# Hybrid convolution and attention layer with a Strassen-style gated feed-forward

A Trainium2 kernel in Tile, and a series of changes to it. Each change is traced through the code, then its result is given.

The kernel normalises 512 tokens, projects them, runs a 31-tap convolution beside eight-head attention with forget gates, merges both branches through sigmoid gates, and adds a gated feed-forward. Most matmuls take fp32 operands split into rounded `hi` and remainder `lo` parts, accumulated in PSUM in three passes. The feed-forward walks 77 products in `seq`: seven Winograd products for each of eleven column blocks. Step n resumes norm generators by `tokens`, runs the conversions of `todo[n]`, issues the weight load that `after` names for `seq[n + 2]`, and calls `one(n)`. Weight quarters and activation operands share 22 `f4` slots, converted weights rotate through three slots each of `raw`, `whi` and `wlo`, and dependencies on tiles and slots order the engines.

## The kernel

This version passes the check below.

~~~python
from contextlib import ExitStack, contextmanager
import concourse.bass as bass
import concourse.tile as tile
from concourse import mybir
from concourse._compat import with_exitstack
from concourse.masks import make_causal_mask, make_identity, make_upper_triangular
F32 = mybir.dt.float32
F32R = mybir.dt.float32r
BF16 = mybir.dt.bfloat16
AF = mybir.ActivationFunctionType
ALU = mybir.AluOpType
AX = mybir.AxisListType
P = 128
S = 512
NT = S // P
D = 1024
KT = D // P
CC = 512
NJ = CC // P
CW = 31
H = 8
HD = 64
AW = H * HD
DFF = 2816
NF = DFF // P
EPS = 1e-6
NEG = -1e30
A1, A2, Q0, K0, V0, GA0, GB0 = 0, 512, 1024, 1536, 2048, 2568, 3592
@with_exitstack
def hybrid_layer(ctx, tc, x, g_mix, w_in, b_forget, w_dw, b_dw, g_ln, b_ln, w_conv_out,
                 g_q, g_k, w_attn_out, w_out, g_ffn, w_ffn_in, w_ffn_out, out):
    nc = tc.nc
    A, G = nc.scalar, nc.gpsimd
    x, out = x[0], out[0]
    w_in, w_conv_out, w_attn_out = w_in[0], w_conv_out[0], w_attn_out[0]
    w_out, w_ffn_in, w_ffn_out = w_out[0], w_ffn_in[0], w_ffn_out[0]
    keep = ctx.enter_context(tc.tile_pool(name="keep", bufs=1))
    wp = ctx.enter_context(tc.tile_pool(name="wp", bufs=2))
    big = ctx.enter_context(tc.tile_pool(name="big", bufs=1))
    sm = ctx.enter_context(tc.tile_pool(name="sm", bufs=4))
    ps = ctx.enter_context(tc.tile_pool(name="ps", bufs=4, space=bass.MemoryType.PSUM))
    side = tc.alloc_tile_pool(name="side", bufs=1, side="right", reuse_waits="tile")
    ctx.enter_context(tc.manual_schedule())
    def acc(n=512):
        return ps.tile([P, n], F32, tag="acc", name="acc")
    def mx(n=512):
        return ps.tile([P, n], F32, tag="mx", name="mx")
    def slot(dt=F32, name="s2"):
        return big.tile([P, 542], dt, tag="s2", bufs=26, name=name)
    def g8(dt=F32, name="g8"):
        return side.tile([P, 4, 512], dt, tag="g8", bufs=5, name=name)
    def x4(dt=F32, name="x4"):
        return big.tile([P, D], dt, tag="x4", bufs=4, name=name)
    def wk(dt=F32, name="wk"):
        return big.tile([P, 512], dt, tag="wk", bufs=4, name=name)
    def split(hi, lo, src):
        A.copy(hi, src)
        V.tensor_tensor(lo, src, hi.bitcast(F32), op=ALU.subtract)
    class Line:
        now = 0
        threads = []
        pe = ve = 0.0
        margin = 1000
        filler = None
        @classmethod
        def pe_adds(cls, ns):
            cls.pe += ns
            while cls.filler and cls.ve <= cls.pe - cls.margin:
                ve = cls.ve
                if next(cls.filler, True):
                    cls.filler = None
                cls.ve += min(ve - cls.pe, 0)
        @classmethod
        def ve_adds(cls, ns):
            cls.ve = max(cls.ve, cls.pe) + ns
        @classmethod
        def spawn(cls, gen, delay=0, order=0):
            th = [cls.now + delay, gen, order]
            cls.threads.append(th)
            return th
        @classmethod
        def step(cls, th):
            try:
                th[0] = cls.now + next(th[1])
            except StopIteration:
                cls.threads.remove(th)
        @classmethod
        def tick(cls):
            cls.now += 1
            for th in sorted(cls.threads, key=lambda th: th[2]):
                while th in cls.threads and th[0] <= cls.now:
                    cls.step(th)
        @classmethod
        def join(cls, *ths):
            for th in ths:
                while th in cls.threads:
                    cls.pe = max(cls.pe, cls.ve)
                    cls.step(th)
    class Clocked:
        def __init__(self, engine, adds):
            self.engine, self.adds = engine, adds
        def __getattr__(self, name):
            f = getattr(self.engine, name)
            def call(out, *args, **kw):
                n = 1
                for d in out.shape[1:]:
                    n *= d
                self.adds(name, n, args)
                return f(out, *args, **kw)
            return call
    def v_adds(name, n, args):
        if name in ("tensor_reduce", "bn_stats"):
            n = 512
        Line.ve_adds((66 + n * (8 if name == "reciprocal" else 1)) / 0.96 + 20)
    def t_adds(name, n, args):
        if name == "transpose":
            Line.pe_adds(56 if args[0].dtype == F32R else 107)
        else:
            Line.pe_adds(max(n / 2.4, 107) if args[0].dtype == F32R else n / 0.6)
    V, T = Clocked(nc.vector, v_adds), Clocked(nc.tensor, t_adds)
    plan = []
    def add_group(w, kt, nk, c0, n, pair=None):
        first = len(plan)
        for k0 in range(0, kt, nk):
            plan.append(dict(w=w, k0=k0, nk=nk, c0=c0, n=n, pair=pair))
        return range(first, len(plan))
    ga1 = [add_group(w_in, KT, 4, A1 + j * P, P, A2 + j * P) for j in range(2)]
    ga2 = add_group(w_in, KT, 2, A1 + 256, 256, A2 + 256)
    gq = add_group(w_in, KT, 2, Q0, 512)
    gk = add_group(w_in, KT, 2, K0, 512)
    gv = [add_group(w_in, KT, 4, V0 + 256, 256 + H), add_group(w_in, KT, 4, V0, 256)]
    order_g = ((1, 0), (1, 1), (0, 0), (0, 1))
    gg = [add_group(w_in, KT, 2, (GA0, GB0)[wh] + g * 512, 512) for wh, g in order_g]
    gya = [add_group(w_attn_out, 4, 2, g * 512, 512) for g in range(2)]
    gyc = [add_group(w_conv_out, 4, 2, g * 512, 512) for g in range(2)]
    go = [add_group(w_out, KT, 2, c * 512, 512) for c in range(2)]
    RAW = 3
    by_dma = range(ga2[0], len(plan))
    loaded, ready = [], []
    def halves(d):
        return [(0, d["c0"])] + ([(d["n"], d["pair"])] if d["pair"] is not None else [])
    def w_rows(d, c0):
        rows = d["w"][d["k0"] * P:(d["k0"] + d["nk"]) * P, :].rearrange("(k p) c -> p k c", p=P)
        return rows[:, :, c0:c0 + d["n"]]
    def load(i):
        while len(loaded) <= min(i, len(plan) - 1):
            d = plan[len(loaded)]
            n = d["n"]
            cols = n * (1 if d["pair"] is None else 2)
            raw = wp.tile([P, d["nk"], cols], F32, tag="raw", bufs=RAW, name="wraw")
            for at, c0 in halves(d):
                nc.sync.dma_start(raw[:, :, at:at + n], w_rows(d, c0))
            loaded.append(raw)
    def prepare(i):
        while len(ready) <= min(i, len(plan) - 1):
            load(len(ready))
            raw = loaded[len(ready)]
            loaded[len(ready)] = None
            hi = wp.tile(list(raw.shape), F32R, tag="whi", bufs=3, name="whi")
            lo = wp.tile(list(raw.shape), F32R, tag="wlo", bufs=3, name="wlo")
            A.copy(hi, raw)
            if len(ready) in by_dma:
                d = plan[len(ready)]
                A.activation(lo, raw, AF.Copy, scale=-1.0)
                for at, c0 in halves(d):
                    G.dma_start(lo[:, :, at:at + d["n"]], w_rows(d, c0), accum_op=ALU.add)
            else:
                V.tensor_tensor(lo, raw, hi.bitcast(F32), op=ALU.subtract)
            ready.append((hi, lo))
    def chunk(i):
        prepare(i + 2)
        load(i + 2 + RAW)
        d = plan[i]
        return ready[i][0], ready[i][1], d["k0"], d["nk"]
    def mm3(o, l_hi, l_lo, r_hi, r_lo, first, last):
        T.matmul(o, l_hi, r_hi, start=first, stop=False)
        T.matmul(o, l_hi, r_lo, start=False, stop=False)
        T.matmul(o, l_lo, r_hi, start=False, stop=last)
    def t_block(o, ch, col, r_of, k_end, passes=(0, 1, 2), by_k=True):
        hi, lo, k0, nk = ch
        if by_k and passes == (0, 1, 2):
            order = [(kk, p) for kk in range(nk) for p in passes]
        else:
            order = [(kk, p) for p in passes for kk in range(nk)]
        for kk, p in order:
            T.matmul(o, (hi, hi, lo)[p][:, kk, col:col + P], r_of(k0 + kk)[p == 1],
                     start=k0 + kk == 0 and p == 0, stop=k0 + kk == k_end and p == 2)
    def t_group(group, cols, r_of, done, before=None):
        bank = [acc() for _ in cols]
        k_end = plan[group[-1]]["k0"] + plan[group[-1]]["nk"] - 1
        for i in group:
            ch = chunk(i)
            if before:
                before(i)
            for s, col in enumerate(cols):
                t_block(bank[s], ch, col, r_of, k_end)
                if i == group[-1]:
                    done(s, bank)
                Line.tick()
    def n_group(group, l_of, done, tail=1, accs=acc):
        n = plan[group[0]]["n"]
        bank = [accs(n) for _ in range(NT)]
        k_end = plan[group[-1]]["k0"] + plan[group[-1]]["nk"] - 1
        def one(ch, t):
            hi, lo, k0, nk = ch
            for kk in range(nk):
                l_hi, l_lo = l_of(k0 + kk, t)
                mm3(bank[t], l_hi, l_lo, hi[:, kk, :], lo[:, kk, :], k0 + kk == 0, k0 + kk == k_end)
        body, last = group[:len(group) - tail], group[len(group) - tail:]
        for i in body:
            ch = chunk(i)
            for t in range(NT):
                one(ch, t)
                Line.tick()
        prepare(last[0] + 2)
        load(last[0] + 2 + RAW)
        chs = [ready[i] + (plan[i]["k0"], plan[i]["nk"]) for i in last]
        todo = [(t, ch) for t in range(NT) for ch in chs]
        for t, ch in todo:
            one(ch, t)
            if t == NT - 1 and (tail == 1 or ch is not chs[-1]):
                prepare(last[0] + 3 + [c is ch for c in chs].index(True))
            if ch is chs[-1]:
                done(t, bank[t])
            Line.tick()
    def gain_row(g, queue):
        rows = [slot(name="grow")[0:1, :512] for _ in range(2)]
        for c, r_ in enumerate(rows):
            queue.dma_start(r_, g[:, c * 512:(c + 1) * 512])
        return rows
    def gain_bcast(row, bank):
        res = []
        for c in range(2):
            b_ = bank()
            T.matmul(b_, onesr.bitcast(F32)[0:1, :], row[c], start=True, stop=True)
            res.append(b_)
        return res
    row = gain_row(g_mix, nc.sync)
    onesr = keep.tile([P, P], F32R, name="onesr")
    V.memset(onesr.bitcast(F32), 1.0)
    ident = keep.tile([P, P], F32, name="ident")
    make_identity(nc, ident)
    nhalf = keep.tile([P, 32], F32, name="nhalf")
    V.memset(nhalf, -0.5)
    xt = [x4(name=f"x{t}") for t in range(NT)]
    def load_x(t):
        for c in (0, 512):
            nc.sync.dma_start(xt[t][:, c:c + 512], x[t * P:(t + 1) * P, c:c + 512])
    load_x(0)
    load_x(1)
    load(1)
    load_x(2)
    load_x(3)
    load(2)
    g_ps = gain_bcast(row, acc)
    hT_hi = side.tile([P, KT, S], F32R, name="hT_hi")
    hT_lo = side.tile([P, KT, S], F32R, name="hT_lo")
    def rstd(ss, scale, n=1):
        ms = sm.tile([P, n], F32, tag=f"ms{n}", bufs=4 if n == 1 else 2, name="ms")
        V.tensor_scalar(ms, ss, scale, EPS, op0=ALU.mult, op1=ALU.add)
        return power(ms, n)
    def power(ms, n=1):
        r = sm.tile([P, n], F32, tag=f"rs{n}", bufs=4 if n == 1 else 2, name="rs")
        G.tensor_tensor(r, ms, nhalf[:, :n], op=ALU.pow)
        return r
    def half(tl, c):
        return tl[:, c * 512:c * 512 + 512]
    def mean_sq(dst, tl, c):
        junk = wk(BF16, name="junk")
        A.activation(junk, half(tl, c), AF.Square, scale=D ** -0.5, accum_out=dst[:, c:c + 1])
    def rstd2(ms2):
        ms = sm.tile([P, 1], F32, tag="ms1", name="ms")
        V.scalar_tensor_tensor(ms, ms2[:, 0:1], EPS, ms2[:, 1:2], op0=ALU.add, op1=ALU.add)
        return power(ms)
    def x_stats(t):
        ms2 = sm.tile([P, 2], F32, tag="ms2", name="ms2")
        for c in range(2):
            mean_sq(ms2, xt[t], c)
        return rstd2(ms2)
    def transpose4(src):
        pt = mx()
        for k in range(4):
            T.transpose(pt[:, k * P:(k + 1) * P], src[:, k * P:(k + 1) * P], ident)
        return pt
    def to_hT(t, c, pt, hi, lo):
        split(hi[:, c * 4:c * 4 + 4, t * P:(t + 1) * P], lo[:, c * 4:c * 4 + 4, t * P:(t + 1) * P],
              pt.rearrange("p (k c) -> p k c", c=P))
    def x_scale(t, c, inv):
        V.scalar_tensor_tensor(half(xt[t], c), half(xt[t], c), inv, g_ps[c], op0=ALU.mult, op1=ALU.mult)
    def x_rest(t):
        for c in range(2):
            x_scale(t, c, inv[t])
        yield 3
        for c in range(2):
            to_hT(t, c, transpose4(half(xt[t], c)), hT_hi, hT_lo)
    apad = [None] * NJ
    def conv_in(j, p1, p2, c0=0, n=S):
        sg = wk(name="sg")
        A.activation(sg[:, :n], p2, AF.Sigmoid)
        V.tensor_tensor(apad[j][:, 30 + c0:30 + c0 + n], p1, sg[:, :n], op=ALU.mult)
    for j in range(NJ):
        apad[j] = slot(name=f"apad{j}")
        G.memset(apad[j][:, :30], 0.0)
    def first_pairs(groups, r_hi, r_lo, late, done, early=None):
        (a0, a1), (b0, b1) = groups
        def ahead(i):
            prepare(i)
            load(i + RAW)
        ahead(a0)
        banks = {}
        for i, hf in ((a0, 0), (a1, 0), (b0, 0), (a0, 1), (a1, 1), (b0, 1), (b1, 0), (b1, 1)):
            if i in (a0, b0):
                banks[i, hf] = [(mx if (i, hf) == (b0, 1) else acc)(256) for _ in range(2)]
            bank = banks[i - plan[i]["k0"] // 4, hf]
            cs = slice(hf * 256, hf * 256 + 256)
            r_of = lambda k: (r_hi[:, k, cs], r_lo[:, k, cs])
            if (i, hf) == (a0, 1):
                late()
            passes = (0, 1, 2)
            ahead(i)
            ch = ready[i] + (plan[i]["k0"], plan[i]["nk"])
            if (i, hf) == (a0, 0):
                passes = (1, 2)
                for s in range(2):
                    t_block(bank[s], ch, s * P, r_of, KT - 1, (0,))
                if early:
                    early()
            if (i, hf) == (a1, 0):
                ahead(b0)
            for s in range(2):
                t_block(bank[s], ch, s * P, r_of, KT - 1, passes, by_k=hf == 1)
                if s and hf and i < b1:
                    ahead(b1 + (a0, a1, b0).index(i))
                if s and i in (a1, b1):
                    done(i == b1, bank, hf * 256, 256)
                Line.tick()
    inv = [x_stats(0), None, None, None]
    x_scale(0, 0, inv[0])
    pt0 = [transpose4(half(xt[0], 0))]
    inv[1] = x_stats(1)
    x_scale(0, 1, inv[0])
    x_scale(1, 0, inv[1])
    pt0.append(transpose4(half(xt[0], 1)))
    x_scale(1, 1, inv[1])
    to_hT(0, 0, pt0[0], hT_hi, hT_lo)
    pt1 = transpose4(half(xt[1], 0))
    prepare(0)
    to_hT(1, 0, pt1, hT_hi, hT_lo)
    to_hT(0, 1, pt0[1], hT_hi, hT_lo)
    def x_second():
        pt = transpose4(half(xt[1], 1))
        prepare(1)
        ms2 = sm.tile([P, 2], F32, tag="ms2", name="ms2")
        mean_sq(ms2, xt[2], 0)
        to_hT(1, 1, pt, hT_hi, hT_lo)
        mean_sq(ms2, xt[2], 1)
        inv[2] = rstd2(ms2)
        inv[3] = x_stats(3)
    x_th = [Line.spawn(x_rest(t), t - 2) for t in (2, 3)]
    first_pairs(ga1[:2], hT_hi, hT_lo, lambda: Line.join(*x_th),
                lambda j, bank, c0, n: conv_in(j, bank[0], bank[1], c0, n), x_second)
    identr = side.tile([P, P], F32R, name="identr")
    A.copy(identr, ident)
    prm_n = big.tile([34, CC], F32, tag="wk", bufs=4, name="prm_n")
    G.dma_start(prm_n[:CW, :], w_dw[0])
    G.dma_start(prm_n[CW:CW + 1, :], b_dw)
    G.dma_start(prm_n[CW + 1:CW + 2, :], g_ln)
    G.dma_start(prm_n[CW + 2:CW + 3, :], b_ln)
    gqk = side.tile([P, 2, HD], F32, name="gqk")
    G.dma_start(gqk[:, 0, :], g_q.broadcast_to([P, HD]))
    G.dma_start(gqk[:, 1, :], g_k.broadcast_to([P, HD]))
    bf = side.tile([P, H], F32, name="bf")
    G.dma_start(bf, b_forget.broadcast_to([P, H]))
    tri = big.tile([P, P], F32, tag="wk", bufs=4, name="tri")
    make_upper_triangular(nc, tri, 1.0, diag=True)
    mask = side.tile([P, S], F32, name="mask")
    G.memset(mask, 0.0)
    make_causal_mask(nc, mask[:, 384:512], NEG)
    trir = side.tile([P, P], F32R, name="trir")
    prm = side.tile([P, NJ, 34], F32, name="prm")
    h_r = lambda k: (hT_hi[:, k, :], hT_lo[:, k, :])
    h_l = lambda k, t: (hT_hi[:, k, t * P:(t + 1) * P], hT_lo[:, k, t * P:(t + 1) * P])
    pp = mx()
    for j in range(NJ):
        T.transpose(pp[:, j * 34:(j + 1) * 34], prm_n[:, j * P:(j + 1) * P], ident[:34, :34])
    V.tensor_copy(prm.rearrange("p j c -> p (j c)"), pp[:, :NJ * 34])
    A.copy(trir, tri)
    V.tensor_tensor(gqk[:, 0, :], gqk[:, 0, :], gqk[:, 1, :], op=ALU.mult)
    V.tensor_scalar(gqk[:, 0, :], gqk[:, 0, :], HD ** -0.5, None, op0=ALU.mult)
    cv = [slot(name=f"cv{j}") for j in range(NJ)]
    def conv():
        for js in ((0, 1), (2, 3)):
            for tap in range(CW):
                for j in js:
                    yield False
                    if tap == 0:
                        V.tensor_scalar(cv[j][:, :S], apad[j][:, 0:S], prm[:, j, 0:1], prm[:, j, CW:CW + 1],
                                        op0=ALU.mult, op1=ALU.add)
                    else:
                        V.scalar_tensor_tensor(cv[j][:, :S], apad[j][:, tap:tap + S], prm[:, j, tap:tap + 1],
                                               cv[j][:, :S], op0=ALU.mult, op1=ALU.add)
    Line.filler = conv()
    def conv_done(s, bank):
        if s % 2:
            conv_in(2 + s // 2, bank[s - 1], bank[s])
    t_group(ga2, [0, 256, 128, 384], h_r, conv_done)
    def qk_done(dst):
        def done(t, b):
            A.copy(dst[:, t, :], b)
        return done
    def qk_norm(dst, gain):
        ssh = sm.tile([P, NT * H], F32, tag="ssh", bufs=2, name="ssh")
        for t in range(NT):
            sq = wk(name="sq")
            A.activation(sq, dst[:, t, :], AF.Square)
            yield 1
            V.tensor_reduce(ssh[:, t * H:(t + 1) * H], sq.rearrange("p (h d) -> p h d", d=HD), axis=AX.X, op=ALU.add)
        inv = rstd(ssh, 1.0 / HD, NT * H)
        yield 8
        for t in range(NT):
            d3 = dst[:, t, :].rearrange("p (h d) -> p h d", d=HD)
            V.tensor_tensor(d3, d3, inv[:, t * H:(t + 1) * H].unsqueeze(2).to_broadcast([P, H, HD]), op=ALU.mult)
            if gain is not None:
                yield 1
                G.tensor_tensor(d3, d3, gain.unsqueeze(1).to_broadcast([P, H, HD]), op=ALU.mult)
            yield 1
    qn, kn = g8(name="qn"), g8(name="kn")
    n_group(gq, h_l, qk_done(qn))
    qn_th = Line.spawn(qk_norm(qn, gqk[:, 0, :]))
    n_group(gk, h_l, qk_done(kn))
    kn_th = Line.spawn(qk_norm(kn, None))
    vv = [[slot(F32R, "vv") for _ in range(2)] for _ in range(NT)]
    v4 = lambda t, g: vv[t][g][:, :512].rearrange("p (q b s d) -> p q b s d", b=2, s=2, d=HD)
    fz = side.tile([P, NT, H], F32, name="fz")
    def v_done(g):
        def done(t, b):
            raw = wk(name="v")
            n = 256 + H * g
            A.copy(raw[:, :n], b[:, :n])
            if g == 1:
                V.tensor_tensor(fz[:, t, :], raw[:, 256:256 + H], bf, op=ALU.add)
            src = raw[:, :256].rearrange("p (q b d) -> p q b d", b=2, d=HD)
            for odd in range(2):
                A.copy(v4(t, g)[:, :, odd, odd, :], src[:, :, odd, :])
            for odd in range(2):
                G.tensor_tensor(v4(t, g)[:, :, odd, 1 - odd, :], src[:, :, odd, :],
                                v4(t, g)[:, :, odd, odd, :].bitcast(F32), op=ALU.subtract)
        return done
    c_q = side.tile([P, NT, H, 2], F32R, name="c_q")
    c_k = side.tile([P, NT, H, 2], F32R, name="c_k")
    def forget():
        scr, scr_r = wk(name="scr"), wk(F32R, name="scr_r")
        part = lambda tl, i: tl[:, i * NT * H:(i + 1) * NT * H].rearrange("p (t h) -> p t h", h=H)
        az, e, t1, t2, sr, lf, pre, c_n = (part(scr, i) for i in range(8))
        V.tensor_scalar(az, fz, -1.0, None, op0=ALU.mult)
        V.tensor_tensor(az, az, fz, op=ALU.max)
        A.activation(e, az, AF.Exp, scale=-1.0)
        yield 2
        V.tensor_scalar(az, fz, 0.0, None, op0=ALU.min)
        V.tensor_scalar(t1, e, 2.0, None, op0=ALU.add)
        V.reciprocal(t1, t1)
        V.tensor_tensor(t1, t1, e, op=ALU.mult)
        V.tensor_tensor(t2, t1, t1, op=ALU.mult)
        V.tensor_scalar(sr, t2, 1.0 / 15, None, op0=ALU.mult)
        for n in (13, 11, 9, 7, 5, 3):
            V.scalar_tensor_tensor(sr, sr, 1.0 / n, t2, op0=ALU.add, op1=ALU.mult)
        V.scalar_tensor_tensor(sr, sr, 1.0, t1, op0=ALU.add, op1=ALU.mult)
        V.scalar_tensor_tensor(lf, sr, -2.0, az, op0=ALU.mult, op1=ALU.add)
        V.memset(pre[:, 0, :], 0.0)
        for t in range(1, NT):
            V.tensor_tensor(pre[:, t, :], pre[:, t - 1, :], lf[:, t - 1, :], op=ALU.add)
        lf_hi, lf_lo, pr_hi, pr_lo = (part(scr_r, i) for i in range(4))
        split(lf_hi, lf_lo, lf)
        split(pr_hi, pr_lo, pre)
        yield 4
        co = mx()[:, :NT * H]
        fl2 = lambda a_: a_.rearrange("p t h -> p (t h)")
        T.matmul(co, trir, fl2(lf_hi), start=True, stop=False)
        T.matmul(co, trir, fl2(lf_lo), start=False, stop=False)
        T.matmul(co, onesr, fl2(pr_hi), start=False, stop=False)
        T.matmul(co, onesr, fl2(pr_lo), start=False, stop=True)
        V.tensor_copy(c_n, co.rearrange("p (t h) -> p t h", h=H))
        split(c_q[:, :, :, 0], c_q[:, :, :, 1], c_n)
        V.tensor_scalar(c_k, c_q.bitcast(F32), -1.0, None, op0=ALU.mult)
    n_group(gv[0], h_l, v_done(1))
    fg_th = Line.spawn(forget())
    n_group(gv[1], h_l, v_done(0))
    sq_t, sk_t = [], []
    for i in range(2):
        a_ = side.tile([P, NT, 196], F32R, name=f"sq{i}")
        b_ = side.tile([P, NT, 132], F32R, name=f"sk{i}")
        G.memset(a_.bitcast(F32)[:, :, 194:196], 1.0)
        G.memset(b_.bitcast(F32)[:, :, 128:130], 1.0)
        sq_t.append(a_)
        sk_t.append(b_)
    OT = [None] * 4
    def h_split(h):
        hs = slice(h * HD, (h + 1) * HD)
        sq, sk = sq_t[h % 2], sk_t[h % 2]
        A.copy(sk[:, :, 64:128], kn[:, :, hs])
        A.copy(sq[:, :, 0:64], qn[:, :, hs])
        A.copy(sq[:, :, 64:128], sq[:, :, 0:64].bitcast(F32))
        G.tensor_tensor(sk[:, :, 0:64], kn[:, :, hs], sk[:, :, 64:128].bitcast(F32), op=ALU.subtract)
        G.tensor_tensor(sq[:, :, 128:192], qn[:, :, hs], sq[:, :, 0:64].bitcast(F32), op=ALU.subtract)
    def h_aug(h):
        G.tensor_copy(sq_t[h % 2][:, :, 192:194], c_q[:, :, h, :].bitcast(F32))
        G.tensor_copy(sk_t[h % 2][:, :, 130:132], c_k[:, :, h, :].bitcast(F32))
    def h_tr(src, c0, n, copy):
        pt = mx()
        for t in range(NT):
            T.transpose(pt[:n, t * P:(t + 1) * P].bitcast(F32R), src[:, t, c0:c0 + n], identr)
        o = slot(F32R, "qkt")
        copy(o[:n, :S], pt[:n, :])
        return o
    where = {0: (0, 0), 1: (1, 0), 2: (2, 0), 3: (2, 256)}
    def h_scores(ops):
        k1, q1, k2, q2 = ops
        banks = {3: mx(), 2: mx(), 1: mx()}
        banks[0] = banks[2]
        sp = {}
        for i in (3, 2, 0, 1):
            n = (i + 1) * P
            o = 384 if i == 0 else 0
            qs = slice(i * P, n)
            sp[i] = banks[i][:, o:o + n]
            T.matmul(sp[i], q1[:, qs], k1[:, :n], start=True, stop=False)
            T.matmul(sp[i], q2[:68, qs], k2[:68, :n], start=False, stop=True)
        probs = {}
        nms = {}
        rs_ = {}
        for i in (3, 2, 1, 0):
            n = (i + 1) * P
            pr = wk(name="p")
            nm = sm.tile([P, 1], F32, tag="nm", name="nm")
            V.tensor_tensor_reduce(pr[:, :n], sp[i], mask[:, 512 - n:], -1.0, 3.0e38,
                                   op0=ALU.add, op1=ALU.min, accum_out=nm)
            rsum = sm.tile([P, 1], F32, tag="rsum", name="rsum")
            A.activation(pr[:, :n], pr[:, :n], AF.Exp, bias=nm, scale=-1.0, accum_out=rsum)
            probs[i] = pr
            rs_[i] = rsum
        for i in (3, 2, 1, 0):
            n = (i + 1) * P
            rinv = sm.tile([P, 1], F32, tag="rinv", name="rinv")
            V.reciprocal(rinv, rs_[i])
            V.tensor_scalar(probs[i][:, :n], probs[i][:, :n], rinv, None, op0=ALU.mult)
        return probs
    def h_probsT(probs):
        banks = {}
        for b_, kbs in ((2, (2, 3)), (1, (1,)), (0, (0,))):
            pt = mx()
            for kb in kbs:
                o = where[kb][1]
                for i in range(kb, NT):
                    T.transpose(pt[:, o + (i - kb) * P:o + (i - kb + 1) * P], probs[i][:, kb * P:(kb + 1) * P], ident)
            n = (512, 384, 384)[b_]
            hi, lo = slot(F32R, "pth")[:, :n], slot(F32R, "ptl")[:, :n]
            split(hi, lo, pt[:, :n])
            banks[b_] = (hi, lo)
        return banks
    def h_out(h, banks):
        pv = mx()
        todo = [(kb, 0) for kb in range(NT)] + [(kb, 1) for kb in reversed(range(NT))]
        for kb, w in todo:
            b_, o = where[kb]
            part_ = banks[b_][w]
            n = S - kb * P
            first, last = (kb, w) == todo[0], (kb, w) == todo[-1]
            lv = vv[kb][h // 4][:, (h % 4) * P:(h % 4 + 1) * P]
            T.matmul(pv[:, kb * P:], lv, part_[:, o:o + n], start=first, stop=last)
        if h % 2 == 0:
            OT[h // 2] = big.tile([P, 2, S], F32R, tag="x4", bufs=4, name="OT")
        rs = slice((h % 2) * HD, (h % 2 + 1) * HD)
        rl = slice((1 - h % 2) * HD, (2 - h % 2) * HD)
        o_ = wk(name="o")
        A.copy(o_[rs, :], pv[rl, :])
        V.tensor_tensor(o_[rs, :], pv[rs, :], o_[rs, :], op=ALU.add)
        A.copy(OT[h // 2][rs, 0, :], o_[rs, :])
        G.tensor_tensor(OT[h // 2][rs, 1, :], o_[rs, :], OT[h // 2][rs, 0, :].bitcast(F32), op=ALU.subtract)
    def h_operands(h):
        sq, sk = sq_t[h % 2], sk_t[h % 2]
        k1 = h_tr(sk, 0, 128, A.copy)
        q1 = h_tr(sq, 0, 128, V.tensor_copy)
        yield 1
        k2 = h_tr(sk, 64, 68, A.copy)
        q2 = h_tr(sq, 128, 68, A.copy)
        if h + 1 < H:
            h_split(h + 1)
            h_aug(h + 1)
        return k1, q1, k2, q2
    def attention():
        while any(th in Line.threads for th in (qn_th, kn_th, fg_th)):
            yield 1
        h_split(0)
        h_aug(0)
        yield 4
        ops = yield from h_operands(0)
        yield 2
        probs = h_scores(ops)
        for h in range(H):
            yield 2
            if h + 1 < H:
                ops = yield from h_operands(h + 1)
                yield 2
            else:
                yield 1
            banks = h_probsT(probs)
            yield 2
            h_out(h, banks)
            if h + 1 < H:
                probs = h_scores(ops)
    att_th = Line.spawn(attention())
    gate = {}
    for (wh, g), grp in zip(order_g, gg):
        gt = g8(name="gate")
        gate[wh, g] = gt
        t_group(grp, [0, 128, 256, 384], h_r, lambda s, bank: A.copy(gt[:, s, :], bank[s]))
    aT = []
    def gate_sigmoid(wh):
        for g in range(2):
            for s in range(4):
                A.activation(gate[wh, g][:, s, :], gate[wh, g][:, s, :], AF.Sigmoid)
                yield s % 2
    def conv_norm():
        lnt = []
        def normalise(t):
            pt, mv, r = lnt[t]
            ln = slot(name="ln")[:, :S]
            V.tensor_scalar(ln, pt, mv[:, 0:1], r, op0=ALU.subtract, op1=ALU.mult)
            lnt[t] = ln
        for t in range(NT):
            pt = mx()
            for j in range(NJ):
                T.transpose(pt[:, j * P:(j + 1) * P], cv[j][:, t * P:(t + 1) * P], ident)
            st = sm.tile([P, 6], F32, tag="bst", name="bst")
            V.bn_stats(st, pt)
            mv = sm.tile([P, 2], F32, tag="mv", name="mv")
            V.bn_aggr(mv, st)
            lnt.append((pt, mv, rstd(mv[:, 1:2], 1.0)))
            if t:
                normalise(t - 1)
            yield 1
        normalise(NT - 1)
        yield 3
        for j in range(NJ):
            pt = mx()
            for t in range(NT):
                T.transpose(pt[:, t * P:(t + 1) * P], lnt[t][:, j * P:(j + 1) * P], ident)
            A.activation(cv[j][:, :S], pt, AF.Silu, bias=prm[:, j, CW + 2:CW + 3], scale=prm[:, j, CW + 1:CW + 2])
            hi, lo = slot(F32R, "aThi"), slot(F32R, "aTlo")
            split(hi[:, :S], lo[:, :S], cv[j][:, :S])
            aT.append((hi, lo))
            yield 1
    while Line.filler and not next(Line.filler, True):
        pass
    Line.filler = None
    sig_th = Line.spawn(gate_sigmoid(1))
    def ya_done(g):
        def done(s, bank):
            V.tensor_tensor(gate[1, g][:, s, :], bank[s], gate[1, g][:, s, :], op=ALU.mult)
        return done
    merged, m_ths = [], []
    def m_split(g, s, hi, lo):
        A.copy(hi[:, :S], gate[0, g][:, s, :])
        yield 1 + g
        V.tensor_tensor(lo[:, :S], gate[0, g][:, s, :], hi[:, :S].bitcast(F32), op=ALU.subtract)
    def yc_done(g):
        def done(s, bank):
            V.tensor_tensor(gate[0, g][:, s, :], bank[s], gate[0, g][:, s, :], op=ALU.mult)
            (V if g else G).tensor_tensor(gate[0, g][:, s, :], gate[0, g][:, s, :], gate[1, g][:, s, :], op=ALU.add)
            hi, lo = slot(F32R, "mhi"), slot(F32R, "mlo")
            merged.append((hi, lo))
            m_ths.append(Line.spawn(m_split(g, s, hi, lo), 1 - g))
        return done
    ot_r = lambda k: (OT[k][:, 0, :], OT[k][:, 1, :])
    at_r = lambda k: (aT[k][0][:, :S], aT[k][1][:, :S])
    cols4 = [0, 128, 256, 384]
    ln_th = Line.spawn(conv_norm())
    for g in range(2):
        t_group(gya[g], cols4, ot_r, ya_done(g), before=lambda i: Line.join(att_th) if i == gya[0][1] else None)
    Line.join(sig_th, ln_th)
    row = gain_row(g_ffn, G)
    Line.spawn(gate_sigmoid(0))
    for g in range(2):
        t_group(gyc[g], cols4, at_r, yc_done(g))
    x1 = []
    for t in range(NT):
        xx = x4(name=f"x1_{t}")
        G.dma_start(xx, x[t * P:(t + 1) * P, :])
        x1.append(xx)
    g_bc2 = []
    ms2 = [sm.tile([P, 2], F32, tag="ms2", name="ms2") for _ in range(NT)]
    norm_th = [None] * NT
    def o_done(c):
        def done(t, b):
            V.tensor_tensor(half(x1[t], c), half(x1[t], c), b, op=ALU.add)
            mean_sq(ms2[t], x1[t], c)
            if c == 0 and t == 2:
                Line.spawn(gain2(), 4)
            if c == 1:
                norm_th[t] = Line.spawn(norm2(t), 1, order=-t)
        return done
    def gain2():
        for b_ in gain_bcast(row, mx):
            g_bc2.append(slot(name="gffn")[:, :S])
            A.copy(g_bc2[-1], b_)
        yield 0
    m_l = lambda k, t: (merged[k][0][:, t * P:(t + 1) * P], merged[k][1][:, t * P:(t + 1) * P])
    n_group(go[0], m_l, o_done(0), accs=mx)
    Line.join(*m_ths)
    side.release()
    side = tc.alloc_tile_pool(name="ffn", bufs=1, side="right", reuse_waits="tile")
    KH = KT // 2
    NP = NF // 2
    def f4(dt=F32, name="f4"):
        return side.tile([P, KH, 256], dt, tag="f4", bufs=22, name=name)
    op_n = [0]
    def wp4(dt=F32R, name="wo"):
        tag = ("raw", "whi", "wlo")[op_n[0] % 3]
        op_n[0] += 1
        return wp.tile([P, KH, 256], dt, tag=tag, bufs=3, name=name)
    def raw4(dt=F32R, name="wo"):
        return wp.tile([P, KH, 256], dt, tag="raw", bufs=3, name=name)
    def w_quarter(m, u, c):
        c0 = u * DFF + m * 256
        return w_ffn_in[c * 512:(c + 1) * 512, c0:c0 + 256].rearrange("(k p) c -> p k c", p=P)
    WHERE = {"A11": (0, 0), "A12": (0, 1), "A21": (1, 0), "A22": (1, 1)}
    wq = {}
    def f_load(m, key):
        if m >= NP:
            return
        wq[m, key] = t = f4(name="w" + key)
        nc.sync.dma_start(t, w_quarter(m, *WHERE["A21" if key == "S1" else key]))
        if key == "S1":
            G.dma_start(t, w_quarter(m, 1, 1), accum_op=ALU.add)
    def f_sum(m, key):
        a, b, = {"S2": ("S1", "A11"), "S3": ("A11", "A21"), "S4": ("A12", "A11")}[key]
        o = {"S2": "A11", "S3": "A21", "S4": "A12"}[key]
        V.tensor_tensor(wq[m, o], wq[m, a], wq[m, b], op=ALU.subtract)
    SRC = {1: "A11", 2: "A12", 3: "A12", 4: "A22", 5: "S1", 6: "A11", 7: "A21"}
    ops_ = {}
    def w_neg(m, p, alloc=wp4):
        lo = alloc(F32R, "wl")
        ops_[m, p] = [None, lo]
        A.activation(lo, wq[m, SRC[p]], AF.Copy, scale=-1.0)
        G.dma_start(lo, w_quarter(m, *WHERE[SRC[p]]), accum_op=ALU.add)
    def w_hi(m, p, alloc=wp4):
        hi = alloc(F32R, "wh")
        A.copy(hi, wq[m, SRC[p]])
        ops_.setdefault((m, p), [None, None])[0] = hi
    def w_lo(m, p, alloc=wp4):
        hi, lo = ops_[m, p][0], alloc(F32R, "wl")
        ops_[m, p][1] = lo
        V.tensor_tensor(lo, wq[m, SRC[p]], hi.bitcast(F32), op=ALU.subtract)
    seq = [(0, 1), (0, 2), (1, 1), (1, 2),
           (0, 5), (0, 6), (1, 5), (0, 7), (1, 6), (0, 4), (1, 7), (0, 3), (2, 1), (1, 4), (2, 2), (1, 3)]
    for m in range(2, NP):
        seq += [s_ for s_ in ((m, 5), (m, 6), (m + 1, 1), (m, 7), (m + 1, 2), (m, 4), (m, 3)) if s_[0] < NP]
    at = {s_: n for n, s_ in enumerate(seq)}
    NS = len(seq)
    todo = [[] for _ in range(NS)]
    def plan_for(m, p, lead, fn, *args):
        if (m, p) in at:
            todo[max(at[m, p] - lead, 0)].append((fn, args))
    B11, B21, B22, T1, T2, T3, T4 = range(7)
    B_OF = {1: B11, 2: B21, 3: B22, 4: T4, 5: T1, 6: T2, 7: T3}
    bop = {}
    def b_op(q):
        if q not in bop:
            bop[q] = f4(F32R, "bh"), f4(F32R, "bl")
        return bop[q]
    for key in ("A11", "A12", "S1", "A21", "A22"):
        f_load(0, key)
        if key[:2] == "A1":
            f_load(1, key)
    def k4(t):
        return t[:, :S].rearrange("p (k c) -> p k c", c=P)
    h_raw = {}
    def norm2(t):
        inv = rstd2(ms2[t])
        yield 1
        hh = [wk(name="h2"), wk(name="h2")]
        th, pos = divmod(t, 2)
        cs = slice(pos * P, pos * P + P)
        def scale(c):
            V.scalar_tensor_tensor(hh[c], half(x1[t], c), inv, g_bc2[c], op0=ALU.mult, op1=ALU.mult)
        def turn(c):
            pt = transpose4(hh[c])
            h_raw[t, c] = k4(slot(name="hr"))
            A.copy(h_raw[t, c], k4(pt))
        def t_split(q, src):
            split(b_op(q)[0][:, :, cs], b_op(q)[1][:, :, cs], src)
        def sub(o, a, b):
            V.tensor_tensor(o, a, b, op=ALU.subtract)
        scale(0)
        scale(1)
        if th == 0:
            for c, q in ((0, B11), (1, B21)):
                yield 2
                turn(c)
                t_split(q, h_raw[t, c])
            return
        yield 1000
        turn(0)
        t1 = h_raw[t - 2, 0]
        sub(t1, h_raw[t, 0], t1)
        t_split(T1, t1)
        yield 1000
        turn(1)
        yield 1000
        b22 = h_raw[t, 1]
        t2, t3, t4 = k4(slot(name="t2")), h_raw[t, 0], h_raw[t - 2, 1]
        sub(t2, b22, t1)
        t_split(T2, t2)
        yield 1000
        sub(t3, b22, t3)
        t_split(T3, t3)
        yield 1000
        sub(t4, t4, t2)
        t_split(T4, t4)
        yield 1000
        t_split(B22, b22)
    act = [None] * NF
    X, Y, Z = {}, {}, {}
    def product(m, p):
        hi, lo = ops_.pop((m, p))
        bh, bl = bop[B_OF[p]]
        new = p in (1, 2, 5)
        if p == 1:
            X[m] = acc()
        elif p == 2:
            Z[m] = mx()
        elif p == 5:
            Y[m] = mx()
        o = Z[m] if p == 2 else Y[m] if p in (3, 5) else X[m]
        for f in range(2):
            fs = slice(f * P, f * P + P)
            for w in range(3):
                for k in range(KH):
                    first = new and f + w + k == 0
                    T.matmul(o[:, f * 256:f * 256 + 256], (hi, hi, lo)[w][:, k, fs], (bh, bl, bh)[w][:, k, :],
                             start=first, stop=w == 2 and k == KH - 1, skip_group_check=not (new and f == 0))
    c11, c12, c22 = {}, {}, {}
    def combine(m, p):
        if p == 1:
            c11[m] = wk(name="c11")
            A.copy(c11[m], X[m])
        elif p == 2:
            V.tensor_tensor(c11[m], Z[m], c11[m], op=ALU.add)
            A.activation(c11[m], c11[m], AF.Silu)
        elif p == 6:
            c12[m] = wk(name="c12")
            A.copy(c12[m], X[m])
        elif p == 7:
            c22[m] = slot(name="c22")[:, :S]
            A.copy(c22[m], X[m])
            V.tensor_tensor(c22[m], Y[m], c22[m], op=ALU.add)
        elif p == 4:
            for i in range(2):
                act[2 * m + i] = slot(name="act")[:, :S]
                hs = slice(i * 256, i * 256 + 256)
                V.tensor_tensor(act[2 * m + i][:, :256], c11[m][:, hs], X[m][:, hs], op=ALU.mult)
        elif p == 3:
            V.tensor_tensor(c12[m], Y[m], c12[m], op=ALU.add)
            A.activation(c12[m], c12[m], AF.Silu)
            for i in range(2):
                hs = slice(i * 256, i * 256 + 256)
                V.tensor_tensor(act[2 * m + i][:, 256:], c12[m][:, hs], c22[m][:, hs], op=ALU.mult)
    def prep_first():
        yield 0
        w_neg(0, 1, raw4), w_hi(0, 1, raw4)
        yield 2
        w_neg(0, 2, f4), w_hi(0, 2, f4)
        yield 2
        w_neg(1, 1, f4), w_hi(1, 1, f4)
        f_sum(0, "S3")
        yield 2
        f_sum(0, "S2")
        w_neg(1, 2, f4), w_hi(1, 2, f4)
        yield 1
        f_sum(0, "S4")
        w_hi(0, 5, raw4), w_lo(0, 5, f4)
        yield 1
        f_load(1, "S1")
        f_load(1, "A21")
    def one(n):
        product(*seq[n])
        combine(*seq[n])
    down, acts = {}, {}
    def d_rows(k):
        return w_ffn_out[k * P:(k + 1) * P, :]
    def down_load(k):
        if k < NF:
            raw = wp.tile([P, D], F32, tag="raw", bufs=3, name="wd")
            nc.sync.dma_start(raw, d_rows(k))
            down[k] = raw
    def down_split(k):
        if k < NF:
            raw = down[k]
            hi = wp.tile([P, D], F32R, tag="whi", bufs=3, name="wdh")
            lo = wp.tile([P, D], F32R, tag="wlo", bufs=3, name="wdl")
            A.activation(lo, raw, AF.Copy, scale=-1.0)
            G.dma_start(lo, d_rows(k), accum_op=ALU.add)
            A.copy(hi, raw)
            down[k] = hi, lo
    def act_split(k):
        if k < NF:
            hi, lo = f4(F32R, "ah"), f4(F32R, "al")
            hi, lo = (t.rearrange("p k c -> p (k c)")[:, :S] for t in (hi, lo))
            split(hi, lo, act[k])
            acts[k] = hi, lo
    for m in range(NP):
        if m > 1:
            for p in (1, 2):
                plan_for(m, p, 5, w_neg, m, p)
                plan_for(m, p, 2, w_hi, m, p)
        plan_for(m, 4, 5, w_neg, m, 4)
        plan_for(m, 4, 2, w_hi, m, 4)
        if m > 0:
            plan_for(m, 5, 4, f_sum, m, "S3")
            plan_for(m, 5, 3, f_sum, m, "S2")
            plan_for(m, 5, 3, f_sum, m, "S4")
        for p in (5, 6, 7, 3):
            if (m, p) != (0, 5):
                plan_for(m, p, 2, w_hi, m, p)
                plan_for(m, p, 2, w_lo, m, p)
    after = {}
    for m in range(NP):
        after[m, 5] = (m + 1, "A21" if m else "A22")
        after[m, 6] = (m + 2, "A11") if m + 2 < NP else (m + 1, "A22")
        after[m, 7 if m else 4] = (m + 2, "A12")
        if 0 < m < NP - 2:
            after[m, 4] = (m + 1, "A22")
        after[m, 3] = (m + 2, "S1")
    first_th = Line.spawn(prep_first(), 1)
    n_group(go[1], m_l, o_done(1), tail=3)
    Line.join(first_th, norm_th[0], norm_th[1])
    n2, n3 = (lambda: Line.step(norm_th[2])), (lambda: Line.step(norm_th[3]))
    tokens = {1: (n3, n2, n2), 2: (n3, n3, n2), 3: (n3, n2), 4: (n3, n2), 5: (n3,), 6: (n2, n3)}
    for n in range(NS):
        for th in tokens.get(n, ()):
            th()
        for fn, args in todo[n]:
            fn(*args)
        if n + 2 < NS and seq[n + 2] in after:
            f_load(*after[seq[n + 2]])
        one(n)
        if n >= NS - 4:
            i = n - NS + 4
            if i < 3:
                down_load(i)
            if i > 0:
                down_split(i - 1)
            if i > 1:
                act_split(i - 2)
    banks = [(acc, acc, mx, mx)[i % 4]() for i in range(8)]
    for k in range(NF):
        down_load(k + 3)
        if k > 0:
            down_split(k + 2)
        act_split(k + 2)
        hi, lo = down[k]
        for i in range(8):
            t, c = divmod(i, 2)
            ts, cs = slice(t * P, (t + 1) * P), slice(c * 512, (c + 1) * 512)
            mm3(banks[i], acts[k][0][:, ts], acts[k][1][:, ts], hi[:, cs], lo[:, cs], k == 0, k == NF - 1)
            if k == NF - 1:
                V.tensor_tensor(x1[t][:, cs], x1[t][:, cs], banks[i], op=ALU.add)
                nc.sync.dma_start(out[t * P:(t + 1) * P, cs], x1[t][:, cs])
    side.release()
_INS = ["x", "g_mix", "w_in", "b_forget", "w_dw", "b_dw", "g_conv_ln", "b_conv_ln", "w_conv_out",
        "g_q", "g_k", "w_attn_out", "w_out", "g_ffn", "w_ffn_in", "w_ffn_out"]
_OUTS = [((1, 512, 1024), "float32")]
def kernel(**inputs):
    import numpy as _np
    import concourse.bacc as _bacc
    from concourse.bass_utils import run_bass_kernel_spmd as _run
    nc = _bacc.Bacc("TRN2", target_bir_lowering=False, num_devices=1)
    arrays, args = {}, []
    for name in _INS:
        a = _np.ascontiguousarray(inputs[name])
        arrays[f"in_{name}_dram"] = a
        args.append(nc.dram_tensor(f"in_{name}_dram", a.shape, mybir.dt.from_np(a.dtype), kind="ExternalInput").ap())
    for i, (shape, dtype) in enumerate(_OUTS):
        dt = mybir.dt.from_np(_np.dtype(dtype))
        args.append(nc.dram_tensor(f"out_{i}_dram", shape, dt, kind="ExternalOutput").ap())
    with tile.TileContext(nc) as tc:
        hybrid_layer(tc, *args)
    r = _run(nc, [arrays], core_ids=[0])
    return r.results[0]["out_0_dram"]
~~~

## The check

Each version is built for the chip and then run in the instruction-level simulator with its race detector on. The run must end, and the outputs must be finite and agree with the reference within bounds. A version can fail by a data race (a PSUM bank conflict among them), a semaphore race, a deadlock, NaN or inf, wrong values, a read of memory that it has not written, or a refusal by the build. The simulator fills memory that was never written with NaN and refuses most reads of bytes that still belong to an earlier tile. Tile gives a tile its slot at its first write; tiles of one tag take their slots in the order in which the code first writes them, while other ready work may be reordered; a deadlock over slots is found when the kernel is built.

## Change 1, to the kernel above

~~~diff
--- before.py
+++ after.py
@@ -921,16 +921,15 @@
             plan_for(m, 5, 3, f_sum, m, "S4")
         for p in (5, 6, 7, 3):
             if (m, p) != (0, 5):
-                plan_for(m, p, 2, w_hi, m, p)
-                plan_for(m, p, 2, w_lo, m, p)
+                plan_for(m, p, 3, w_hi, m, p)
+                plan_for(m, p, 3, w_lo, m, p)
     after = {}
     for m in range(NP):
-        after[m, 5] = (m + 1, "A21" if m else "A22")
-        after[m, 6] = (m + 2, "A11") if m + 2 < NP else (m + 1, "A22")
-        after[m, 7 if m else 4] = (m + 2, "A12")
-        if 0 < m < NP - 2:
-            after[m, 4] = (m + 1, "A22")
-        after[m, 3] = (m + 2, "S1")
+        after[m, 5] = (m + 1, "A22")
+        after[m, 6] = (m + 2, "A11")
+        after[m, 7] = (m + 2, "A12")
+        after[m, 4] = (m + 2, "S1")
+        after[m, 3] = (m + 2, "A21")
     first_th = Line.spawn(prep_first(), 1)
     n_group(go[1], m_l, o_done(1), tail=3)
     Line.join(first_th, norm_th[0], norm_th[1])
~~~

The hi and lo conversions of products 5, 6, 7 and 3 move from two steps ahead to three, and `after` becomes one uniform load schedule. Two things are to be checked: whether every `f_load` in the new order gets one of the 22 `f4` slots without a circular wait, and whether each `wq` quarter is loaded once, before `w_neg`, `f_sum` or `w_hi` reads it.

`f4` holds 19 tiles on entering the loop: eight quarters, four for `B11` and `B21`, and seven conversions from `prep_first`. By the tokens of step 6, `T1` to `T4` and `B22` add ten and loads add four, while products consume the seven conversions and `(0, "A11")`, `(1, "S1")`, `(0, "A21")` and `(1, "A11")` are finished: 22. `f_load(3, "A11")` waits for `w_hi(0, 4)` at step 7, `(2, "A21")` from step 9 for `w_hi(1, 4)` at 11, `(3, "S1")` from 11 for `w_lo(1, 3)` at 12. Each releasing conversion reads a quarter loaded earlier, so no wait closes a circle.

Block 1 gets `"A22"` from `(0, 5)`; later blocks get `"A22"` from block m-1 and the other four from block m-2, once each. `(2, "A12")` is loaded at step 5, before `w_neg(2, 2)` at 9. `(2, "A21")` has its slot at 11, before `f_sum(2, "S3")` at 12. In `todo[13]` the sums precede `w_hi(2, 5)`.

A `wp4` tile whose tag is full, as `w_lo(0, 7)` at step 4, waits only for that step's product, whose operands are already converted.

Verdict: it passes the check.

Result: the version passed the check.

## Change 2, to the kernel above

~~~diff
--- before.py
+++ after.py
@@ -921,13 +921,13 @@
             plan_for(m, 5, 3, f_sum, m, "S4")
         for p in (5, 6, 7, 3):
             if (m, p) != (0, 5):
-                plan_for(m, p, 2, w_hi, m, p)
-                plan_for(m, p, 2, w_lo, m, p)
-    after = {}
+                plan_for(m, p, 3, w_hi, m, p)
+                plan_for(m, p, 3, w_lo, m, p)
+    after = {(0, 1): (1, "A21")}
     for m in range(NP):
         after[m, 5] = (m + 1, "A21" if m else "A22")
         after[m, 6] = (m + 2, "A11") if m + 2 < NP else (m + 1, "A22")
-        after[m, 7 if m else 4] = (m + 2, "A12")
+        after[m, 7] = (m + 2, "A12")
         if 0 < m < NP - 2:
             after[m, 4] = (m + 1, "A22")
         after[m, 3] = (m + 2, "S1")
@@ -935,10 +935,11 @@
     n_group(go[1], m_l, o_done(1), tail=3)
     Line.join(first_th, norm_th[0], norm_th[1])
     n2, n3 = (lambda: Line.step(norm_th[2])), (lambda: Line.step(norm_th[3]))
-    tokens = {1: (n3, n2, n2), 2: (n3, n3, n2), 3: (n3, n2), 4: (n3, n2), 5: (n3,), 6: (n2, n3)}
+    tokens = {0: (n2,), 1: (n2,), 2: (n3, n3, n2), 3: (n3, n2), 4: (n3, n2), 5: (n3,), 6: (n3, n2), 7: (n3,)}
     for n in range(NS):
         for th in tokens.get(n, ()):
-            th()
+            if th is n2 and norm_th[2] in Line.threads or th is n3 and norm_th[3] in Line.threads:
+                th()
         for fn, args in todo[n]:
             fn(*args)
         if n + 2 < NS and seq[n + 2] in after:
~~~

Conversions for products 5, 6, 7 and 3 move one step earlier, `after` is edited for block 0, and `tokens` resumes `norm_th[2]` and `norm_th[3]` on a new, guarded schedule. Two things are to be checked: whether `f4` slots for `B22` and the early `(2, "A12")` load are freed by work queued ahead of them, and whether each `bop` operand is fully written before its first `product`.

`f4` holds 19 tiles on entering the loop and 20 at the end of step 4. At step 5 `w_lo(1, 6)` finishes `(1, "A11")`, and `(2, "A12")` takes the count back to 20. The two `B22` tiles at step 6 make exactly 22, so neither waits. `f_load(3, "A11")`, behind them, waits for `w_hi(0, 4)` at step 7, a copy of a quarter loaded before the loop. The `(0, 1)` entry is never looked up, because `seq[n + 2]` starts at `seq[2]`.

`norm_th[2]` enters the loop past its two `scale` calls and needs six resumes; `tokens` gives steps 0, 1, 2, 3, 4 and 6. `norm_th[3]` stands before its `scale` calls and needs seven: 2, 2, 3, 4, 5, 6 and 7. `T1` is complete at step 2 for product 4, `T2` at 4 for 5, `T3` at 5 for 7, `T4` at 6 for 9, `B22` at 7 for 11. The guard holds at each resume.

A `wp4` tile whose tag is full, as `w_lo(0, 7)` at step 4, waits for that step's product, converted earlier.

Verdict: it passes the check.

Result: the version passed the check.

## Change 3, on top of change 2

~~~diff
--- before.py
+++ after.py
@@ -912,22 +912,22 @@
         if m > 1:
             for p in (1, 2):
                 plan_for(m, p, 5, w_neg, m, p)
-                plan_for(m, p, 2, w_hi, m, p)
+                plan_for(m, p, 3, w_hi, m, p)
         plan_for(m, 4, 5, w_neg, m, 4)
-        plan_for(m, 4, 2, w_hi, m, 4)
+        plan_for(m, 4, 3, w_hi, m, 4)
         if m > 0:
             plan_for(m, 5, 4, f_sum, m, "S3")
             plan_for(m, 5, 3, f_sum, m, "S2")
             plan_for(m, 5, 3, f_sum, m, "S4")
         for p in (5, 6, 7, 3):
             if (m, p) != (0, 5):
-                plan_for(m, p, 3, w_hi, m, p)
-                plan_for(m, p, 3, w_lo, m, p)
-    after = {(0, 1): (1, "A21")}
+                plan_for(m, p, 2, w_hi, m, p)
+                plan_for(m, p, 2, w_lo, m, p)
+    after = {}
     for m in range(NP):
         after[m, 5] = (m + 1, "A21" if m else "A22")
         after[m, 6] = (m + 2, "A11") if m + 2 < NP else (m + 1, "A22")
-        after[m, 7] = (m + 2, "A12")
+        after[m, 7 if m else 4] = (m + 2, "A12")
         if 0 < m < NP - 2:
             after[m, 4] = (m + 1, "A22")
         after[m, 3] = (m + 2, "S1")
~~~

The `w_hi` calls of products 1, 2 and 4 move to three steps ahead, while the other conversions and `after` return to their earlier settings and the newer `tokens` stay. Two things are to be checked: whether `f4` slots for `B22` at step 6 are freed by work queued earlier, and whether the three slots each of `raw`, `whi` and `wlo` serve the new `wp4` order without a circular wait.

After the load of `(2, "A21")` at step 4 all 22 `f4` slots are held. `product(0, 5)` in that step releases its `lo` tile, and `w_lo(0, 7)` at step 5 releases `(0, "A21")`. Step 5 loads nothing, since `(0, 7)` has no entry. `norm_th[2]` therefore finds 20 held at step 6, and `B22` takes the last two. `todo[6]` then finishes `(0, "A22")` and `(1, "A11")` before `f_load(3, "A11")`.

At step 9 `w_hi(2, 1)` draws `whi`, held by `w_hi(0, 4)`, `w_neg(2, 1)` and `w_lo(1, 7)`. `w_neg(2, 2)` draws `wlo`, held by `w_neg(0, 4)`, `w_neg(1, 4)` and `w_hi(0, 3)`. Both wait for `product(0, 4)` of the same step. Its weights were converted at steps 4 and 6 and `T4` is complete at step 6, so it needs nothing behind the waiting conversions.

After step 9 only `w_lo(m, 7)`, in blocks 2 to 9, finds its `wp4` tag full. It takes the slot that `product(m, 6)` of the same step frees, with operands converted two steps earlier.

Verdict: it passes the check.

Result: the version passed the check.

## Change 4, on top of change 3

~~~diff
--- before.py
+++ after.py
@@ -912,9 +912,9 @@
         if m > 1:
             for p in (1, 2):
                 plan_for(m, p, 5, w_neg, m, p)
-                plan_for(m, p, 3, w_hi, m, p)
+                plan_for(m, p, 2, w_hi, m, p)
         plan_for(m, 4, 5, w_neg, m, 4)
-        plan_for(m, 4, 3, w_hi, m, 4)
+        plan_for(m, 4, 2, w_hi, m, 4)
         if m > 0:
             plan_for(m, 5, 4, f_sum, m, "S3")
             plan_for(m, 5, 3, f_sum, m, "S2")
~~~

The `w_hi` calls of products 1, 2 and 4 return from three steps ahead to two, with the guarded `tokens` schedule left in place. Two things are to be checked: whether the `f4` slots that `norm_th[2]` takes for `B22` at step 6 are freed by work queued before it, and whether `norm_th[3]` completes each `bop` operand before the `product` that first reads it.

After the load of `(2, "A21")` at step 4, `f4` is full: twelve operand tiles from `B11` to `T4`, nine quarters and the `lo` of product (0, 5). `product(0, 5)` at step 4 releases that `lo`, and `w_lo(0, 7)` at step 5 releases `(0, "A21")`. No load follows at step 5, because `(0, 7)` has no entry. The two `B22` tiles at step 6 bring 20 to 22 without waiting on later code. `w_lo(1, 6)` then frees a slot for `(3, "A11")`, and `w_hi(0, 4)` at step 7 frees one for `(2, "A12")`.

`norm_th[3]` has run only `rstd2` before the loop and has seven resumes left; `tokens` gives steps 2, 2, 3, 4, 5, 6 and 7. Its halves land at step 2 for `T1`, 4 for `T2`, 5 for `T3`, 6 for `T4` and 7 for `B22`. The first readers are products 4, 5, 7, 9 and 11, each later.

No `wp4` tag is full at a draw until `w_lo(2, 7)` at step 17, which takes the slot that `product(2, 6)` of that step frees.

Verdict: it passes the check.

Result: the version passed the check.

## Change 5, to the kernel above

~~~diff
--- before.py
+++ after.py
@@ -912,9 +912,9 @@
         if m > 1:
             for p in (1, 2):
                 plan_for(m, p, 5, w_neg, m, p)
-                plan_for(m, p, 2, w_hi, m, p)
+                plan_for(m, p, 3, w_hi, m, p)
         plan_for(m, 4, 5, w_neg, m, 4)
-        plan_for(m, 4, 2, w_hi, m, 4)
+        plan_for(m, 4, 3, w_hi, m, 4)
         if m > 0:
             plan_for(m, 5, 4, f_sum, m, "S3")
             plan_for(m, 5, 3, f_sum, m, "S2")
~~~

The `w_hi` calls of products 1, 2 and 4 are planned three steps ahead instead of two. Two things are to be checked: whether each `wp4` tile in the new order gets a `raw`, `whi` or `wlo` slot freed by a product that does not depend on later conversions, and whether each `w_hi` still follows its `w_neg` and precedes the `f_sum` that overwrites its source.

At step 9 `w_hi(2, 1)` draws a `whi` tile while `w_hi(0, 4)`, `w_neg(2, 1)` and `w_lo(1, 7)` hold all three. `w_neg(2, 2)` next draws `wlo`, held by `w_neg(0, 4)`, `w_neg(1, 4)` and `w_hi(0, 3)`. `product(0, 4)` of step 9 releases one of each. Its weights were converted at steps 4 and 6, `T4` was complete at step 5, and `X[0]` was last copied at step 7, so it does not depend on either waiting conversion. After step 9 only `w_lo(m, 7)` meets a full tag, and `product(m, 6)` of the same step, converted two steps before, frees it.

`w_neg` stays five steps ahead and creates `ops_[m, p]`; `w_hi`, three ahead, fills entry 0 through `setdefault`. For block 2 the copies run at steps 9 and 11, after the loads at steps 3 and 7. `f_sum(2, "S2")` and `f_sum(2, "S4")` overwrite the two sources at step 13. In later blocks the copies run eight and six steps before product 5, the sums three. `"A22"` is overwritten by no sum, and its earlier copy only releases its `f4` slot sooner.

Verdict: it passes the check.

Result: the version passed the check.

## Change 6, to the kernel above

~~~diff
--- before.py
+++ after.py
@@ -728,7 +728,7 @@
     def f_load(m, key):
         if m >= NP:
             return
-        wq[m, key] = t = f4(name="w" + key)
+        wq[m, key] = t = (wp4 if (m, key) == (1, "A21") else f4)(F32, "w" + key)
         nc.sync.dma_start(t, w_quarter(m, *WHERE["A21" if key == "S1" else key]))
         if key == "S1":
             G.dma_start(t, w_quarter(m, 1, 1), accum_op=ALU.add)
~~~

The `(1, "A21")` quarter is now loaded into a rotating `wp4` tile instead of an `f4` tile, which shifts every later `wp4` tag by one. Two things are to be checked: whether the three `raw` slots serve later conversions without a circular wait while this quarter lives until `w_lo(1, 7)`, and whether the shifted tags leave `down_load` and `down_split` slots that free in queue order.

`prep_first` puts both parts of product (0, 1) and the `hi` of (0, 5) into `raw`, and `(1, "A21")` draws a fourth. Its DMA waits for `product(0, 1)` at step 0, which needs nothing behind it in that queue; its first reader is `f_sum(1, "S3")` at step 2. At step 6 `w_lo(1, 6)` finds `raw` held by this quarter, `w_neg(0, 4)` and `w_hi(0, 7)`. It waits for `product(0, 7)` at step 7, whose weights were converted at step 5 and `T3` by step 4. At step 8 `w_neg(1, 4)` takes the slot of `product(1, 6)`, converted at step 6. `w_lo(1, 7)` then releases the quarter.

At the end, `w_lo(10, 3)` draws `raw` at step 74 with `w_neg(10, 4)`, `w_lo(10, 7)` and the first `down_load` tile in it; `product(10, 7)` of that step frees one. `down_load(1)` then finds `raw` full and waits for `down_split(0)`, which reads only the first loaded row block. That split finds one earlier tile in `whi` and one in `wlo`, so it proceeds and its two reads free the slot.

Verdict: it passes the check.

Result: the version passed the check.

## Change 7, on top of change 1

~~~diff
--- before.py
+++ after.py
@@ -712,14 +712,12 @@
     KH = KT // 2
     NP = NF // 2
     def f4(dt=F32, name="f4"):
-        return side.tile([P, KH, 256], dt, tag="f4", bufs=22, name=name)
+        return side.tile([P, KH, 256], dt, tag="f4", bufs=23, name=name)
     op_n = [0]
     def wp4(dt=F32R, name="wo"):
         tag = ("raw", "whi", "wlo")[op_n[0] % 3]
         op_n[0] += 1
         return wp.tile([P, KH, 256], dt, tag=tag, bufs=3, name=name)
-    def raw4(dt=F32R, name="wo"):
-        return wp.tile([P, KH, 256], dt, tag="raw", bufs=3, name=name)
     def w_quarter(m, u, c):
         c0 = u * DFF + m * 256
         return w_ffn_in[c * 512:(c + 1) * 512, c0:c0 + 256].rearrange("(k p) c -> p k c", p=P)
@@ -744,13 +742,19 @@
         A.activation(lo, wq[m, SRC[p]], AF.Copy, scale=-1.0)
         G.dma_start(lo, w_quarter(m, *WHERE[SRC[p]]), accum_op=ALU.add)
     def w_hi(m, p, alloc=wp4):
-        hi = alloc(F32R, "wh")
-        A.copy(hi, wq[m, SRC[p]])
-        ops_.setdefault((m, p), [None, None])[0] = hi
-    def w_lo(m, p, alloc=wp4):
-        hi, lo = ops_[m, p][0], alloc(F32R, "wl")
-        ops_[m, p][1] = lo
-        V.tensor_tensor(lo, wq[m, SRC[p]], hi.bitcast(F32), op=ALU.subtract)
+        src = wq[m, SRC[p]]
+        if p == 4:
+            hi = src.bitcast(F32R)
+        else:
+            hi = alloc(F32R, "wh")
+        A.copy(hi, src)
+        if p in (1, 2, 4):
+            ops_[m, p][0] = hi
+        else:
+            ops_[m, p] = [hi, src.bitcast(F32R)]
+    def w_lo(m, p):
+        hi, lo = ops_[m, p]
+        V.tensor_tensor(lo, lo.bitcast(F32), hi.bitcast(F32), op=ALU.subtract)
     seq = [(0, 1), (0, 2), (1, 1), (1, 2),
            (0, 5), (0, 6), (1, 5), (0, 7), (1, 6), (0, 4), (1, 7), (0, 3), (2, 1), (1, 4), (2, 2), (1, 3)]
     for m in range(2, NP):
@@ -867,7 +871,7 @@
                 V.tensor_tensor(act[2 * m + i][:, 256:], c12[m][:, hs], c22[m][:, hs], op=ALU.mult)
     def prep_first():
         yield 0
-        w_neg(0, 1, raw4), w_hi(0, 1, raw4)
+        w_neg(0, 1), w_hi(0, 1)
         yield 2
         w_neg(0, 2, f4), w_hi(0, 2, f4)
         yield 2
@@ -878,7 +882,7 @@
         w_neg(1, 2, f4), w_hi(1, 2, f4)
         yield 1
         f_sum(0, "S4")
-        w_hi(0, 5, raw4), w_lo(0, 5, f4)
+        w_hi(0, 5), w_lo(0, 5)
         yield 1
         f_load(1, "S1")
         f_load(1, "A21")
@@ -912,9 +916,9 @@
         if m > 1:
             for p in (1, 2):
                 plan_for(m, p, 5, w_neg, m, p)
-                plan_for(m, p, 2, w_hi, m, p)
+                plan_for(m, p, 3, w_hi, m, p)
         plan_for(m, 4, 5, w_neg, m, 4)
-        plan_for(m, 4, 2, w_hi, m, 4)
+        plan_for(m, 4, 3, w_hi, m, 4)
         if m > 0:
             plan_for(m, 5, 4, f_sum, m, "S3")
             plan_for(m, 5, 3, f_sum, m, "S2")
@@ -934,15 +938,16 @@
     n_group(go[1], m_l, o_done(1), tail=3)
     Line.join(first_th, norm_th[0], norm_th[1])
     n2, n3 = (lambda: Line.step(norm_th[2])), (lambda: Line.step(norm_th[3]))
-    tokens = {1: (n3, n2, n2), 2: (n3, n3, n2), 3: (n3, n2), 4: (n3, n2), 5: (n3,), 6: (n2, n3)}
+    tokens = {0: (n2,), 1: (n2,), 2: (n3, n3, n2), 3: (n3, n2), 4: (n3, n2), 5: (n3, n2), 6: (n3,)}
     for n in range(NS):
         for th in tokens.get(n, ()):
-            th()
+            if th is n2 and norm_th[2] in Line.threads or th is n3 and norm_th[3] in Line.threads:
+                th()
         for fn, args in todo[n]:
             fn(*args)
-        if n + 2 < NS and seq[n + 2] in after:
-            f_load(*after[seq[n + 2]])
         one(n)
+        if seq[n] in after:
+            f_load(*after[seq[n]])
         if n >= NS - 4:
             i = n - NS + 4
             if i < 3:
~~~

Some hi and lo operands are now formed in place in `f4` tiles, `f4` grows to 23 buffers, loads follow their product, and `tokens` is rewritten. Two things are to be checked: whether the `f4` pool fits SBUF and frees each slot without a circular wait, and whether `tokens` resumes `norm_th[2]` and `norm_th[3]` often enough to write all of `B22` before `product(0, 3)`.

`f4` tiles are [P, 4, 256] fp32, 4096 bytes per partition, so `bufs=23` asks for 94208 bytes. When the "ffn" pool is allocated, `side` has been released, but `keep`, `wp`, `big` and `sm` stand. `wp` has nine slots of 4224 bytes, the size of the `gv[0]` chunk of 4 by 264: 38016. `big` has 26 slots of 2176, four of 4096 and four of 2048: 81152. `keep` has 1152. That is 120320 bytes before `sm`. The Trainium skill's page on SBUF gives about 208 KiB usable per partition, which leaves about 92,600 bytes. 94208 does not fit, so the pool cannot be placed.

`tokens` holds a second fault. `norm_th[2]` gets its six resumes, at steps 0 to 5. `norm_th[3]` needs seven but appears six times, at 2, 2, 3, 4, 5 and 6, ending with `T4`. Columns 128 to 255 of `B22` would stay unwritten when `product(0, 3)` reads them. That would show only when the kernel runs; the pool is refused earlier, while it is being built.

Verdict: the build refuses it.

Result: the version was refused by the build.

~~~text
ValueError: Not enough space for pool "ffn" with 92 kb per partition, max_allocated=0 in MemoryType.SB. There was 88.59375 kb per partition left
  Pool allocated at kernel.py:711
  line 991, in kernel: hybrid_layer(tc, *args)
~~~

## Change 8, on top of change 3

~~~diff
--- before.py
+++ after.py
@@ -912,9 +912,9 @@
         if m > 1:
             for p in (1, 2):
                 plan_for(m, p, 5, w_neg, m, p)
-                plan_for(m, p, 3, w_hi, m, p)
+                plan_for(m, p, 2, w_hi, m, p)
         plan_for(m, 4, 5, w_neg, m, 4)
-        plan_for(m, 4, 3, w_hi, m, 4)
+        plan_for(m, 4, 2, w_hi, m, 4)
         if m > 0:
             plan_for(m, 5, 4, f_sum, m, "S3")
             plan_for(m, 5, 3, f_sum, m, "S2")
@@ -927,7 +927,7 @@
     for m in range(NP):
         after[m, 5] = (m + 1, "A21" if m else "A22")
         after[m, 6] = (m + 2, "A11") if m + 2 < NP else (m + 1, "A22")
-        after[m, 7 if m else 4] = (m + 2, "A12")
+        after[m, 7] = (m + 2, "A12")
         if 0 < m < NP - 2:
             after[m, 4] = (m + 1, "A22")
         after[m, 3] = (m + 2, "S1")
~~~

The `w_hi` calls of products 1, 2 and 4 return to two steps ahead, and the `(2, "A12")` load moves from the `(0, 4)` entry to `(0, 7)`. Two things are to be checked: whether the `f4` slots for both `B22` tiles at step 6 are freed by work queued ahead of their writes, and whether `(2, "A12")` arrives before `w_neg(2, 2)` without a circular wait.

At the end of step 5 `f4` holds 21 tiles: twelve operands from `B11` to `T4`, two quarters of block 0, four of block 1 and three of block 2. At step 6 the `hi` of `B22`, copied by ScalarE, takes slot 22, and the `lo`, written by VectorE, waits. `w_lo(1, 6)` would free a slot but stands behind it on VectorE, and the Trainium skill's PSUM page calls these queues strict FIFO. ScalarE goes on: `w_hi(1, 6)`, then `norm_th[3]`'s copy into columns 128 to 255 of the same `hi`, which the waiting `lo` does not read, then `w_hi(0, 4)` at step 7. Their sources come from earlier instructions, and the products of steps 5 and 6 leave `raw` a free slot. `w_hi(0, 4)` finishes `(0, "A22")`, the `lo` gets that slot, and `w_lo(1, 6)` frees the next for `(3, "A11")`.

`(2, "A12")` is issued at step 5, after `w_lo(0, 7)` has released `(0, "A21")` and brought the count to 20, so its DMA has a slot at once. `w_neg(2, 2)` reads it at step 9, `w_hi(2, 2)` at 12, and `f_sum(2, "S4")` overwrites it at 13. Step 7 loads nothing, because `(0, 4)` has no entry.

Verdict: it passes the check.

Result: the version passed the check.

## Change 9, to the kernel above

~~~diff
--- before.py
+++ after.py
@@ -921,9 +921,9 @@
             plan_for(m, 5, 3, f_sum, m, "S4")
         for p in (5, 6, 7, 3):
             if (m, p) != (0, 5):
-                plan_for(m, p, 2, w_hi, m, p)
-                plan_for(m, p, 2, w_lo, m, p)
-    after = {}
+                plan_for(m, p, 3, w_hi, m, p)
+                plan_for(m, p, 3, w_lo, m, p)
+    after = {(0, 1): (1, "A21")}
     for m in range(NP):
         after[m, 5] = (m + 1, "A21" if m else "A22")
         after[m, 6] = (m + 2, "A11") if m + 2 < NP else (m + 1, "A22")
~~~

The `w_hi` and `w_lo` calls of products 5, 6, 7 and 3 move to three steps ahead, and `after` gains a `(0, 1)` entry naming `(1, "A21")`. Two things are to be checked: whether the `raw`, `whi` and `wlo` slots serve the earlier `wp4` tiles without a circular wait, and whether `(1, "A21")` is loaded only once, so that `f_sum` results in it survive.

The earlier conversions meet full tags at several steps. At step 4 `w_lo(0, 7)` finds `raw` held by tiles of products (0, 5), (0, 6) and (1, 5), and `product(0, 5)` of that step frees one. At step 8 `w_hi(0, 3)` waits in `whi` for `product(1, 6)`, at 9 `w_neg(2, 2)` for `product(0, 4)`, at 12 `w_hi(2, 2)` in `raw` for `product(2, 1)`. In later blocks `w_hi(m + 1, 1)` waits for `product(m, 5)` and `w_lo(m + 1, 6)` for `product(m, 4)`. Each wait is for the product of its own step, and a product reads only weights converted two or more steps before. No product needs the conversion that waits for it.

Loads are looked up as `seq[n + 2]` with n from 0, so `seq[0]`, which is `(0, 1)`, is never examined. `prep_first` alone loads `(1, "A21")`; `(0, 5)` names `(1, "A22")`. `f_sum(1, "S3")` overwrites the quarter at step 2, and `w_hi(1, 7)` and `w_lo(1, 7)` read that result at step 7.

The other loads keep their steps, and four kinds of quarter are released one step sooner, so `f4` stays within 22.

Verdict: it passes the check.

Result: the version passed the check.
